# A change to a kernel

A Trainium2 kernel in raw Bass. Each change is traced through the code before it is run; then its result is given, and at the end why.

## The inputs

From the reference program:

~~~python
D_MODEL = 1024
BATCH = 1
SEQ = 512
DEPTH = 1
MEM_LEN = 256
EPS = 1e-6
POOL_WINDOWS = (2, 4, 8, 16)
POOL_GROUPS = len(POOL_WINDOWS)
POOL_GROUP_DIM = D_MODEL // 8
POOL_WIDTH = POOL_GROUPS * POOL_GROUP_DIM
MAX_WINDOW = max(POOL_WINDOWS)
SWA_HEAD_DIM = 64
SWA_HEADS = D_MODEL // SWA_HEAD_DIM
SWA_KV_HEADS = 2
SWA_GROUP = SWA_HEADS // SWA_KV_HEADS
SWA_WIDTH = SWA_HEADS * SWA_HEAD_DIM
SWA_KV_WIDTH = SWA_KV_HEADS * SWA_HEAD_DIM
WINDOW = 128
BLOCK = 128
ROPE_THETA = 10000.0
MEM_HEADS = 4
MEM_HEAD_DIM = D_MODEL // 8
MEM_WIDTH = MEM_HEADS * MEM_HEAD_DIM
N_BRANCHES = 3
IN_WIDTH = POOL_WIDTH + SWA_WIDTH + 2 * SWA_KV_WIDTH + MEM_WIDTH + N_BRANCHES * D_MODEL
PEER_HEADS = 8
N_KEYS = 128
N_EXPERTS = N_KEYS * N_KEYS
PEER_KEY_DIM = 256
PEER_HALF = PEER_KEY_DIM // 2
PEER_TOPK = 16
PEER_CHUNK = 128
NEG_INF = -1e30
kernel_name = "hybrid_pool_swa_mem_peer_block"
_drawn_inputs = setup_inputs
def setup_inputs(seed: int = 0) -> dict:
    key = jax.random.key(seed)
    ks = jax.random.split(key, 24)
    L, D = DEPTH, D_MODEL
    nrm = jax.random.normal
    x = nrm(ks[0], (BATCH, SEQ, D), jnp.float32)
    mem = nrm(ks[1], (BATCH, MEM_LEN, D), jnp.float32)
    positions = (jnp.arange(SEQ, dtype=jnp.int32)[None, :]
                 + jax.random.randint(ks[2], (BATCH, 1), 0, 1024, dtype=jnp.int32))
    return {
        "x": x,
        "mem": mem,
        "positions": positions,
        "norm1_g": 1.0 + 0.05 * nrm(ks[3], (L, D), jnp.float32),
        "mem_norm_g": 1.0 + 0.05 * nrm(ks[4], (L, D), jnp.float32),
        "w_in": nrm(ks[5], (L, D, IN_WIDTH), jnp.float32) * D ** -0.5,
        "w_pool": nrm(ks[6], (L, POOL_GROUPS, POOL_GROUP_DIM, POOL_GROUP_DIM), jnp.float32) * POOL_GROUP_DIM ** -0.5,
        "pool_scale": 1.0 + 0.1 * nrm(ks[7], (L, POOL_WIDTH), jnp.float32),
        "attn_sinks": 0.5 * nrm(ks[8], (L, SWA_HEADS), jnp.float32),
        "w_mem_kv": nrm(ks[9], (L, D, 2 * MEM_WIDTH), jnp.float32) * D ** -0.5,
        "w_branch_pool": nrm(ks[10], (L, POOL_WIDTH, D), jnp.float32) * POOL_WIDTH ** -0.5,
        "w_branch_swa": nrm(ks[11], (L, SWA_WIDTH, D), jnp.float32) * SWA_WIDTH ** -0.5,
        "w_branch_mem": nrm(ks[12], (L, MEM_WIDTH, D), jnp.float32) * MEM_WIDTH ** -0.5,
        "w_out": nrm(ks[13], (L, D, D), jnp.float32) * D ** -0.5,
        "norm2_g": 1.0 + 0.05 * nrm(ks[14], (L, D), jnp.float32),
        "peer_w_q": nrm(ks[15], (L, D, PEER_HEADS * PEER_KEY_DIM), jnp.float32) * D ** -0.5,
        "peer_sub_keys": nrm(ks[16], (L, PEER_HEADS, 2, N_KEYS, PEER_HALF), jnp.float32) * PEER_HALF ** -0.5,
        "peer_u": nrm(ks[17], (L, N_EXPERTS, D), jnp.float32) * D ** -0.5,
        "peer_v": nrm(ks[18], (L, N_EXPERTS, D), jnp.float32) * 0.5,
        "final_norm_g": 1.0 + 0.05 * nrm(ks[19], (D,), jnp.float32),
    }
def setup_inputs(seed=0):
    import zlib
    import numpy as np
    out = dict(_drawn_inputs(seed))
    spreads = {}
    factors = {'mem_norm_g': 3.722, 'attn_sinks': 8.0}
    for name, (base, spread) in spreads.items():
        noise = np.random.default_rng([zlib.crc32(name.encode()), seed]).standard_normal(out[name].shape)
        drawn = base * np.exp(spread * noise) if base else spread * noise
        out[name] = __import__('jax').numpy.asarray(drawn.astype(out[name].dtype))
    for name, factor in factors.items():
        out[name] = (out[name] * factor).astype(out[name].dtype)
    return out
~~~

## The kernel

This version passes the check below. Parts that the changes do not touch are left out, as marked.

~~~python
import math
from contextlib import ExitStack
import concourse.bass as bass
import numpy as np
from concourse import mybir
T, D, P = 512, 1024, 128
TT, KC = T // P, D // P
M = 256
MT = M // P
TD = T - P
DENSE = slice(P, T)
HEAD, WINDOW = 64, 128
POOL_WINDOWS = (2, 4, 8, 16)
PAD = max(POOL_WINDOWS)
PEER_H, TOPK, NKEYS = 8, 16, 128
HK = PEER_H * TOPK
NEXP = NKEYS * NKEYS
NI = NEXP // P
NEG = -1e30
BELOW = -3.0e38
EPS = 1e-6
S_KM, S_VM, S_K, S_V, S_POOL = 0, 4, 8, 9, 10
S_Q, S_QM, S_GATE = 14, 22, 26
GATE_CHUNKS = 5
S_OUT = S_GATE + GATE_CHUNKS * KC
S_PQ = S_OUT + KC
S_U = S_PQ + 2 * PEER_H
S_EV = S_U + NI
CHUNKS = S_EV + NI
RAW = 4
Q_ORDER = [q // 2 + 4 * (q % 2) for q in range(8)]
R_KM, R_K, R_V, R_POOL, R_Q, R_QM, R_PQ, R_U = 0, 4, 5, 6, 10, 18, 22, 38
I_PLAIN, I_GATES = 64, 48
I_SPREAD = 2
I_TAIL = NI - I_PLAIN - I_GATES
TOK_I = TD // I_GATES
STAGE_T = 48
BLOCKS = TD // STAGE_T
PER = STAGE_T // TOK_I
GROUP = 8
SMALLS = 6
QUARTERED = 28
AHEAD = 6
SLOTS = 8
TOP_DOTS, TAIL_DOTS = 12, 12
GATE_DOTS0 = (TT - 1) * TOP_DOTS
LATE_DOTS0 = GATE_DOTS0 + I_GATES + TAIL_DOTS
GELU_I = 28
GATHER_C = 14
def late_dots(i):
    if i < GELU_I - 2:
        return min(HK, LATE_DOTS0 + (i + 1) * 4 // 3)
    return min(2 * HK, HK + max(0, i - GELU_I + 1) * 4 // 3)
def gather_after(g):
    if g < GATE_DOTS0:
        return GATHER_C + 2 + g * 13 // 10
    if g < LATE_DOTS0:
        return I_PLAIN + g - GATE_DOTS0 - SLOTS + 2
    return NI - 4 + next(i for i in range(NI) if late_dots(i) > g)
GATE_PARTS, GATE_SCALE = 2, 2.0 ** 15
def build(nc, dram, out):
    f32, f32r, f16, u32, i32 = (mybir.dt.float32, mybir.dt.float32r, mybir.dt.float16,
                                mybir.dt.uint32, mybir.dt.int32)
    ACT, ALU, AX = mybir.ActivationFunctionType, mybir.AluOpType, mybir.AxisListType
    with ExitStack() as ctx:
        arena_size = 212800
        arena = ctx.enter_context(nc.sbuf_tensor("arena", [P, arena_size], mybir.dt.uint8))
# ... lines 68 to 70 left out
            def __init__(self, at):
                self.at = at
            def __call__(self, name, shape, dt=f32):
                size = int(np.prod(shape)) * (2 if dt == f16 else 4)
                line = 512 if size % 512 == 0 else 64
                at = (arena_at + self.at + line - 1) // line * line
                t = nc.alloc_sbuf_tensor_at(name, [P] + list(shape), dt, offset=at)
                self.at = at - arena_at + size
                assert self.at <= arena_size, (name, self.at)
                return t
# ... lines 81 to 129 left out
        qr = a("qr", [2, T])
# ... lines 131 to 150 left out
        IF = r("IF", [TT, HK])
        JF = r("JF", [TT, HK])
        FV = r("FV", [TT, HK])
# ... lines 154 to 174 left out
        GT = o("GT", [TD])
# ... lines 176 to 192 left out
        both01 = ctx.enter_context(nc.psum_tensor("both01", [P, 1024], f32))
        bank = [both01[:, 0:512], both01[:, 512:1024]]
        bank += [ctx.enter_context(nc.psum_tensor(f"bank{b}", [P, 512], f32)) for b in range(2, 8)]
        def mem_scores(u, n):
            return bank[2 + 2 * (u % 2) + n // 2][:, n % 2 * M:(n % 2 + 1) * M]
        def sem(name):
            return ctx.enter_context(nc.semaphore(name))
        raw_loaded = [sem(f"raw_loaded{i}") for i in range(RAW)]
        hi_ready, lo_ready, chunk_used = sem("hi_ready"), sem("lo_ready"), sem("chunk_used")
        value_lo_ready = sem("value_lo_ready")
        proj_read = sem("proj_read")
# ... lines 204 to 214 left out
        swapped, rotated = sem("swapped"), sem("rotated")
# ... lines 216 to 218 left out
        scored, score_read, capped = sem("scored"), sem("score_read"), sem("capped")
# ... lines 220 to 243 left out
            def __init__(self, eng, own):
                self.eng, self.own, self.value, self.made = eng, own, 0, 0
            def __call__(self, ins):
                ins.then_inc(self.own, 1)
                self.value, self.made = self.value + 1, self.made + 1
                self.eng.wait_ge(self.own, self.value)
        @block.sync
        def _(sp):
# ... lines 252 to 254 left out
            def load(n, slot, fresh=False, value=None):
                if value is not None:
                    sp.wait_ge(value_lo_ready, value)
                elif not fresh:
                    sp.wait_ge(lo_ready, n - RAW + 1)
                sp.dma_start(raw[:, slot, :], stream[bass.ds(n, 1), :, :].rearrange("n p c -> p (n c)")
                             ).then_inc(raw_loaded[slot], 16)
# ... lines 262 to 283 left out
            def store_g(block, half, piece):
                q = NI // GROUP // 4
                rows = slice(piece * q * GROUP, (piece + 1) * q * GROUP)
                sp.dma_start(g_rows[piece * q:(piece + 1) * q, :, bass.ds(block, 1), :].rearrange(
                                 "g j b c -> j g (b c)"),
                             gstage[:, half, rows, :].rearrange("j (g i) t -> j g (i t)", i=GROUP)
                             ).then_inc(g_stored[half], 16)
# ... lines 291 to 293 left out
            def gate_block(b0, half, first=False):
                for k in range(PER):
                    at = I_PLAIN + half * PER + k
                    load(b0 * PER + (first_u + at), (first_u + at) % RAW)
                    if not first:
                        if k == 0:
                            sp.wait_ge(gate_read, b0 * (2 * PER) + (half * 2 * PER + 2))
                        if k < 4:
                            store_g(b0 + (half - 1), 1 - half, k)
# ... lines 303 to 307 left out
            def reload_a(j0, dj, fresh=False):
                slot = dj % 4
                if not fresh:
                    sp.wait_ge(weighted, j0 * 2 + (2 * dj - 6))
                sp.dma_start(a_in[:, 2 * slot:2 * slot + 2, :].rearrange("p n c -> p (n c)"),
                             a_rows[bass.ds(j0 + dj, 1), :, :].rearrange("n p c -> p (n c)")
                             ).then_inc(a_loaded[slot], 16)
            def reload_g(group, slot, done=None):
                if done is not None:
                    sp.wait_ge(weighted, done)
                sp.dma_start(g_in[:, slot, :, :, :].rearrange("j b i t -> j (b i t)"),
                             g_rows[bass.ds(group, 1), :, :, :].rearrange("g j b c -> j (g b c)")
                             ).then_inc(g_loaded[slot], 16)
# ... lines 321 to 340 left out
            left = CHUNKS - nxt
            def value_step(j0, k, more=True, again=True):
                if more:
                    load(j0 * 2 + (nxt + k), (nxt + k) % RAW, value=j0 * 2 + (nxt + k - RAW + 1 - S_EV))
                if k % 2 and again:
                    reload_a(j0, k // 2 + 4)
# ... lines 347 to 367 left out
        def _(pool):
# ... lines 369 to 384 left out
            pool.iota(rcnt[:, :, :], pattern=[[0, 4], [1, PAD]], base=1, channel_multiplier=0,
                      allow_small_or_imprecise_dtypes=True).then_inc(consts, 1)
            def low(n, k, pieces=1):
                pool.wait_ge(hi_ready, n + 1)
                for at in range(0, D, D // pieces):
                    cols = slice(at, at + D // pieces)
                    last = pool.tensor_tensor(w_lo[:, k % 2, cols], raw[:, k % RAW, cols],
                                              w_hi[:, k % 2, cols].bitcast(f32), ALU.subtract)
                last.then_inc(lo_ready, 1)
# ... lines 394 to 402 left out
            def gather(g):
                if g == 0:
                    pool.wait_ge(ids_ready, 1)
                if g >= SLOTS:
                    pool.wait_ge(dotted, g - SLOTS + 1)
                pool.indirect_dma_start(rows[:, g % SLOTS, :], None, table,
                                        bass.IndirectOffsetOnAxis(idx[:, g // HK, g % HK:g % HK + 1], 0)
                                        ).then_inc(gathered[g % SLOTS], 16)
# ... lines 411 to 418 left out
        def _(pe):
            passes = ((w_hi, 0), (w_hi, 1), (w_lo, 0))
            def chunk(n):
                pe.wait_ge(lo_ready, n + 1)
            def product(dst, slot, rhs, k0=0, k1=KC, r0=0, used=True, before=None):
                for k in range(k0, k1):
                    if before is not None:
                        before(k)
                    for wi, (w, low) in enumerate(passes):
                        last = pe.matmul(dst, w[:, slot, k * P:(k + 1) * P], rhs[low][:, r0 + k - k0, :],
                                         start=(k == k0 and wi == 0), stop=(k == k1 - 1 and wi == 2))
                if used:
                    last.then_inc(chunk_used, 1)
                return last
            def dense_product(dst, n, slot):
                pe.wait_ge(hi_ready, n + 1)
                for k in range(KC):
                    for low in range(2):
                        pe.matmul(dst, w_hi[:, slot, k * P:(k + 1) * P], hT[low][:, k, DENSE],
                                  start=(k == 0 and low == 0), stop=False)
                pe.wait_ge(lo_ready, n + 1)
                for k in range(KC):
                    last = pe.matmul(dst, w_lo[:, slot, k * P:(k + 1) * P], hT_hi[:, k, DENSE],
                                     start=False, stop=(k == KC - 1))
                last.then_inc(chunk_used, 1)
            hT = (hT_hi, hT_lo)
            memT = (memT_hi, memT_lo)
            yT = (yT_hi, yT_lo)
            def project(n, rn, rhs, cols=T, strict=False, before=None):
                chunk(n)
                if strict:
                    pe.wait_ge(proj_read, rn)
                elif rn >= 2:
                    pe.wait_ge(proj_read, rn - 1)
                product(bank[0 if strict else rn % 2][:, 0:cols], n % 2, rhs, before=before)
            def turn(src, tok_ready, base, k, first=False):
                if k >= 4 or not first:
                    pe.wait_ge(turned_lo, base + max(k - 3, 0))
                for t in range(TT):
                    if k == 0:
                        pe.wait_ge(normed, tok_ready + t)
                    last = pe.transpose(bank[4 + k % 4][:, t * P:(t + 1) * P],
                                        src[:, t, k * P:(k + 1) * P], ident[:, :])
                last.then_inc(turned, 1)
            def split_ready(base):
                return lambda k: pe.wait_ge(turned_lo, base + k + 1)
# ... lines 465 to 476 left out
            for q in range(4):
                chunk(S_VM + q)
                for k in range(2):
                    for m in range(MT):
                        for low_m, w in ((0, w_hi), (0, w_lo), (1, w_hi)):
                            last = pe.matmul(bank[2 + m][:, :], memT[low_m][:, 2 * q + k, m * P:(m + 1) * P],
                                             w[:, q % 2, k * T:(k + 1) * T],
                                             start=(q == 0 and k == 0 and low_m == 0 and w is w_hi),
                                             stop=(q == 3 and k == 1 and low_m == 1))
                last.then_inc(chunk_used, 1)
                turn(xn, MT + 1, KC, 3 + q, first=True)
            turn(xn, MT + 1, KC, KC - 1, first=True)
            project(S_K, R_K, hT, before=split_ready(KC))
            project(S_V, R_V, hT)
            def turn_values():
                pe.wait_ge(proj_read, R_V + 1)
                for t in range(TT):
                    last = pe.transpose(bank[5][:, t * P:(t + 1) * P], vT[:, t * P:(t + 1) * P], ident[:, :])
                last.then_inc(v_turned, 1)
            def mix(gi):
                pe.wait_ge(pooled, gi + 1)
                if gi >= 2:
                    pe.wait_ge(y_lo, gi - 1)
                pe.matmul(bank[6 + gi % 2][:, :], wpool[:, gi, :], ub[:, PAD:], start=True,
                          stop=True).then_inc(mixed, 1)
            for gi in range(4):
                project(S_POOL + gi, R_POOL + gi, hT)
                if gi == 0:
                    turn_values()
                else:
                    mix(gi - 1)
            for u in range(2):
                project(S_Q + u, R_Q + u, hT)
            mix(3)
            def window_values(u):
                kv = u % 2
                for n in range(TT + 1):
                    if n < TT:
                        pe.wait_ge(prob_ready, 4 * u + n + 1)
                        if 4 * u + n >= 2:
                            pe.wait_ge(probT_read, 4 * u + n - 1)
                        for h in range(2):
                            for half in range(n == 0, 2):
                                last = pe.transpose(bank[6 + n % 2][:, (2 * h + half) * P:(2 * h + half + 1) * P],
                                                    prob[u % 2][:, n, h, half * P:(half + 1) * P], ident[:, :])
                        last.then_inc(probT_done, 1)
                    if n == 0 and u >= 1:
                        pe.wait_ge(y_lo, 4 + u)
                    if n >= 1:
                        pe.wait_ge(probT_read, 4 * u + n)
                        first = int(n == 1)
                        for half in range(first, 2):
                            for h in range(2):
                                last = pe.matmul(bank[1][h * HEAD:(h + 1) * HEAD, (n - 1) * P:n * P],
                                                 v_sb[:, kv, n - 2 + half, :],
                                                 probT[:, (n - 1) % 2, (2 * h + half) * P:(2 * h + half + 1) * P],
                                                 start=(half == first), stop=(half == 1))
                last.then_inc(attended, 1)
            def memory_values(u):
                for j in range(2):
                    pe.wait_ge(prob_ready, 32 + 4 * u + 2 * j + 2)
                    pe.wait_ge(probT_read, 32 + 2 * u + j - 1)
                    for n in (2 * j, 2 * j + 1):
                        for half in range(2):
                            last = pe.transpose(bank[6 + j][:, (n % 2 * 2 + half) * P:(n % 2 * 2 + half + 1) * P],
                                                prob[u % 2][:, n, 0, half * P:(half + 1) * P], ident[:, :])
                    last.then_inc(probT_done, 1)
                pe.wait_ge(y_lo, 12 + u)
                for j in range(2):
                    pe.wait_ge(probT_read, 32 + 2 * u + j + 1)
                    for n in (2 * j, 2 * j + 1):
                        for half in range(2):
                            last = pe.matmul(bank[1][:, n * P:(n + 1) * P], vm[:, half, u * P:(u + 1) * P],
                                             probT[:, j, (n % 2 * 2 + half) * P:(n % 2 * 2 + half + 1) * P],
                                             start=(half == 0), stop=(half == 1))
                last.then_inc(attended, 1)
            pe.wait_ge(vm_read, 1)
            pe.wait_ge(v_ready, 1)
            pe.wait_ge(k_ready, 1)
            for u in range(8):
                kv = u % 2
                pe.wait_ge(rotated, 1 + u + 1)
                if u >= 1:
                    pe.wait_ge(score_read, 4 * u)
                for n in range(TT):
                    for h in range(2):
                        last = pe.matmul(bank[2 + 2 * h + n // 2][:, n % 2 * 2 * WINDOW:(n % 2 + 1) * 2 * WINDOW],
                                         qr[h * HEAD:(h + 1) * HEAD, u % 2, n * P:(n + 1) * P],
                                         kdup[h * HEAD:(h + 1) * HEAD, kv, n * P:n * P + 2 * WINDOW],
                                         start=True, stop=True)
                        if n % 2:
                            last.then_inc(scored, 1)
                if u == 1:
                    pe.wait_ge(y_lo, 4)
                if u >= 1:
                    window_values(u - 1)
                project(S_Q + u + 2, R_Q + u + 2, hT, strict=(u > 0))
            for u in range(4):
                pe.wait_ge(proj_read, R_QM + u + 1)
                pe.wait_ge(score_read, 32 if u < 2 else 32 + 4 * (u - 1))
                for n in range(TT):
                    last = pe.matmul(mem_scores(u, n), qr[:, u % 2, n * P:(n + 1) * P], kmT[:, u, :],
                                     start=True, stop=True)
                    if n % 2:
                        last.then_inc(scored, 1)
                if u in (1, 2):
                    project(S_QM + u + 1, R_QM + u + 1, hT, strict=True)
                if u == 0:
                    window_values(7)
                else:
                    memory_values(u - 1)
            memory_values(3)
            with pe.Fori(0, KC - 2 + 1, 2) as c0:
                for dc in range(2):
                    for b in range(3):
                        n = S_GATE + GATE_CHUNKS * dc + b
                        chunk(c0 * GATE_CHUNKS + n)
                        if b == 0:
                            pe.wait_ge(gated, c0 * 3 + (3 * dc + 3))
                        if b == 1 and dc == 0:
                            pe.wait_ge(y_lo, 16)
                        product(bank[b][:, :], n % 2, hT)
                    n = S_GATE + GATE_CHUNKS * dc + 3
                    pe.wait_ge(branch_read, c0 * 3 + (3 * dc + 3))
                    chunk(c0 * GATE_CHUNKS + n)
# ... lines 602 to 604 left out
                    product(bank[5][:, :], (n + 1) % 2, yT, 0, 8, 8)
            def spread_sum(slot, lhs, first, final, before=None, order=range(TT)):
                for t in order:
                    if before is not None:
                        before(t)
                    for w, low_l in ((w_hi, 0), (w_lo, 0), (w_hi, 1)):
                        for half in range(2):
                            last = pe.matmul(bank[2 * t + half][:, :], lhs[low_l][:, t * P:(t + 1) * P],
                                             w[:, slot, half * 512:(half + 1) * 512],
                                             start=first and low_l == 0 and w is w_hi, stop=final and low_l == 1)
                    if final and t < TT - 1:
                        last.then_inc(summed, 1)
                last.then_inc(chunk_used, 1)
            def bank_free(t):
                if t == 0:
                    pe.wait_ge(gated, 3 * KC + 3)
                if t == 1:
                    pe.wait_ge(branch_read, 3 * KC + 3)
# ... lines 623 to 630 left out
            def next_turn(k):
                if k + 4 < KC:
                    turn(x2n, MT + TT + 1, 2 * KC, k + 4)
                pe.wait_ge(turned_lo, 2 * KC + k + 1)
            def queries(c0, dc, before=None):
                rn = R_PQ + dc
                chunk(c0 + (S_PQ + dc))
                pe.wait_ge(proj_read, c0 + (rn - 1))
                product(bank[rn % 2][:, :], (S_PQ + dc) % 2, hT, before=before)
            def sub_scores(c0, dc):
                b = dc % 2
                pe.wait_ge(proj_read, c0 + (R_PQ + dc + 1))
                pe.wait_ge(sub_read, c0 + (dc + 1))
                for t in range(TT):
                    last = pe.matmul(bank[2 + b][:, t * P:(t + 1) * P], qs[:, b, t * P:(t + 1) * P],
                                     subkeys[:, bass.ds(c0 + dc, 1), :], start=True, stop=True)
                last.then_inc(sub_done, 1)
# ... lines 648 to 655 left out
            def experts(i0, di):
                n, rn = S_U + di, R_U + di
                pe.wait_ge(proj_read, rn - 1 + i0)
                dense_product(bank[6 + rn % 2][:, 0:TD], n + i0, n % 2)
            with pe.Fori(0, I_PLAIN - I_SPREAD - 2 + 1, 2) as i0:
# ... lines 661 to 688 left out
            def weigh(i0, di, first=False, final=False):
                n, slot = S_EV + di, di % 2
                assert S_EV % 2 == 0
                def both(t, lhs, w, start=False, stop=False):
                    for half in range(2):
                        last = pe.matmul(bank[2 * t + half][:, :], lhs[:, slot, (t - 1) * P:t * P],
                                         w[:, slot, half * 512:(half + 1) * 512], start=start, stop=stop)
                    return last
                pe.wait_ge(hi_ready, n + i0 + 1)
                pe.wait_ge(weighted_hi, i0 + (di + 1))
                for t in range(1, TT):
                    if first and t == TT - 1:
                        pe.wait_ge(proj_read, R_U + NI)
                    both(t, wT_hi, w_hi, start=first)
                pe.wait_ge(weighted_lo, i0 + (di + 1))
# ... lines 704 to 709 left out
                else:
                    pe.wait_ge(value_lo_ready, i0 + (di + 1))
                    for t in range(1, TT):
                        both(t, wT_lo, w_hi)
                        last = both(t, wT_hi, w_lo, stop=True)
                        if t < TT - 1:
                            last.then_inc(summed, 1)
                last.then_inc(chunk_used, 1)
            for i in range(2):
                weigh(0, i, first=(i == 0))
# ... lines 720 to 725 left out
        def _(act):
# ... lines 727 to 729 left out
            def split(base, loop=0):
                slot = base % RAW
                act.wait_ge(raw_loaded[slot], loop * (16 // RAW) + (base // RAW + 1) * 16)
                if base >= 2:
                    act.wait_ge(chunk_used, loop + (base - 1))
                act.activation(w_hi[:, base % 2, :], raw[:, slot, :], ACT.Copy).then_inc(hi_ready, 1)
            act.wait_ge(eps_set, 1)
# ... lines 737 to 746 left out
            for k in range(KC):
                act.wait_ge(turned, k + 1)
                act.activation(memT_hi[:, k, :], bank[k][:, 0:M], ACT.Copy,
                               scale=gains[:, 1, k:k + 1]).then_inc(turned_hi, 1)
            def deviation(dst, src, t, col):
                step(act.activation(dst[:, t, :], src[:, t, :], ACT.Square, accum_out=ssum[:, col:col + 1]))
                act.activation(std[:, col:col + 1], ssum[:, col:col + 1], ACT.Sqrt, scale=1.0 / D,
                               bias=eps[:, :]).then_inc(std_ready, 1)
            def turn_high(gain, base, k):
                act.wait_ge(turned, base + k + 1)
                act.activation(hT_hi[:, k, :], bank[4 + k % 4][:, :], ACT.Copy,
                               scale=gains[:, gain, k:k + 1]).then_inc(turned_hi, 1)
            def x_deviation(t):
                act.wait_ge(x_loaded[t], 16)
                deviation(xn, x_sb, t, 2 + t)
            for h in range(4):
                if h < 2:
                    for t in (2 * h, 2 * h + 1):
                        x_deviation(t)
                act.wait_ge(chunk_used, S_KM + h + 1)
                split(S_KM + h + 2)
                act.activation(kmT[:, h, :], bank[(R_KM + h) % 2][:, 0:M], ACT.Copy).then_inc(proj_read, 1)
                if h >= 1:
                    turn_high(0, KC, h - 1)
            for q in range(4):
                split(S_VM + q + 2)
                turn_high(0, KC, 3 + q)
            turn_high(0, KC, KC - 1)
            for m in range(MT):
                last = act.activation(vm[:, m, :], bank[2 + m][:, :], ACT.Copy)
            last.then_inc(vm_read, 1)
            act.wait_ge(angles, 2)
            act.activation(cosT[:, :], cosT[:, :], ACT.Sin).then_inc(sines, 1)
            act.activation(sinT[:, :], sinT[:, :], ACT.Sin, scale=freq[:, 1:2]).then_inc(sines, 1)
            def swap(j, rn, n):
                act.wait_ge(chunk_used, n + 1)
                if j >= 1:
                    act.wait_ge(rotated, j)
                b = rn % 2 if j < 3 else 0
                for qd in range(4):
                    last = act.activation(swp[32 * qd:32 * qd + 32, :],
                                          bank[b][32 * (qd ^ 1):32 * (qd ^ 1) + 32, :], ACT.Copy)
                last.then_inc(swapped, 1)
            split(S_K + 2)
            swap(0, R_K, S_K)
            split(S_V + 2)
            act.wait_ge(chunk_used, S_V + 1)
            act.wait_ge(proj_read, R_K + 1)
            act.activation(vT[:, :], bank[R_V % 2][:, :], ACT.Copy).then_inc(proj_read, 1)
            def double_keys():
                act.wait_ge(rotated, 1)
                for kv in range(2):
                    for h in range(2):
                        last = act.activation(kdup[h * HEAD:(h + 1) * HEAD, kv, WINDOW:],
                                              k_rot[kv * HEAD:(kv + 1) * HEAD, :], ACT.Copy)
                last.then_inc(k_ready, 1)
            def place_values():
                act.wait_ge(v_turned, 1)
                vb = bank[5][:, :].rearrange("p (t c) -> p t c", t=TT)
                for kv in range(2):
                    last = act.activation(v_sb[:, kv, :, :], vb[:, :, kv * HEAD:(kv + 1) * HEAD], ACT.Copy)
                last.then_inc(v_ready, 1)
            def mix_high(gi):
                act.wait_ge(mixed, gi + 1)
                act.activation(yT_hi[:, gi, :], bank[6 + gi % 2][:, :], ACT.Copy,
                               scale=pscale[:, gi:gi + 1]).then_inc(y_hi, 1)
# ... lines 813 to 822 left out
            mix_high(3)
            def next_q(n, ahead=True):
                if ahead:
                    split(S_Q + n + 3)
                if n + 1 < 8:
                    swap(2 + n, R_Q + n + 1, S_Q + n + 1)
                else:
                    act.wait_ge(chunk_used, S_Q + n + 2)
                    act.activation(qr[:, (n + 1) % 2, :], bank[0][:, :], ACT.Copy).then_inc(proj_read, 1)
            def turn_probs(count, made):
                for n in range(count):
                    act.wait_ge(probT_done, made + n + 1)
                    first = int(count == TT and n == 0)
                    blocks = "p (h f q) -> p h f q"
                    act.activation(probT[:, n % 2, :].rearrange(blocks, h=2, f=2)[:, :, first:, :],
                                   bank[6 + n % 2][:, :].rearrange(blocks, h=2, f=2)[:, :, first:, :],
                                   ACT.Copy).then_inc(probT_read, 1)
            def outputs_high(row, made):
                act.wait_ge(attended, made)
                act.activation(yT_hi[:, row, :], bank[1][:, :], ACT.Copy).then_inc(y_hi, 1)
# ... lines 843 to 874 left out
            with act.Fori(0, KC - 4 + 1, 4) as c0:
                for dc in range(4):
                    for q in range(GATE_CHUNKS):
# ... lines 878 to 881 left out
                        if q < 3:
                            act.wait_ge(chunk_used, c0 * GATE_CHUNKS + (base + 1))
                            act.activation(sg[:, q, :], bank[q][:, :], ACT.Sigmoid).then_inc(gated, 1)
                    act.wait_ge(merged, c0 + (dc + 1))
# ... lines 886 to 894 left out
            with act.Fori(0, 2 * PEER_H - 4 + 1, 4) as c0:
                for dc in range(4):
                    base = S_PQ + dc
                    act.wait_ge(chunk_used, base + 1 + c0)
                    split(base + 2, loop=c0)
                    act.activation(qs[:, dc % 2, :], bank[(R_PQ + dc) % 2][:, :], ACT.Copy).then_inc(proj_read, 1)
            def gelu(i0, di, j0):
                base = S_U + di
                split(base + 2, loop=i0)
                act.wait_ge(chunk_used, base + 1 + i0)
                if not (isinstance(i0, int) and i0 + di < 4):
                    if di % 2 == 0:
                        act.wait_ge(a_stored[di % 4 // 2], (i0 + di // 4 * 4) * 4)
                act.activation(abuf[:, di % 4, :], bank[6 + (R_U + di) % 2][:, 0:TD],
                               ACT.Gelu_apprx_tanh).then_inc(proj_read, 1)
                if di % 2:
                    at = di % 4 // 2
                    act.wait_ge(proj_read, i0 + (R_U + di + 1))
                    act.dma_start(dram["a"][bass.ds(j0 + di // 2, 1), :, :].rearrange("n p c -> p (n c)"),
                                  abuf[:, 2 * at:2 * at + 2, :].rearrange("p n c -> p (n c)")
# ... lines 915 to 941 left out
            def weigh_high(i0, di):
                act.wait_ge(weighted, i0 + (di + 1))
                act.activation(wT_hi[:, di % 2, :], wf[:, di % 2, :], ACT.Copy).then_inc(weighted_hi, 1)
# ... lines 945 to 951 left out
            def weigh_four(i0):
                for di in range(4):
                    weigh_high(i0, di + 1)
                    split(S_EV + di + 2, loop=i0)
# ... lines 956 to 971 left out
        def _(dve):
# ... lines 973 to 975 left out
            for buf in (ub, sA, sB):
                dve.memset(buf[:, 0:PAD], 0.0)
            def normalise(dst, src, t, col):
                dve.tensor_scalar(dst[:, t, :], src[:, t, :], rstd[:, col:col + 1], None, ALU.mult).then_inc(normed, 1)
            dve.wait_ge(std_ready, 1)
            step(dve.reciprocal(rstd[:, 0:MT], std[:, 0:MT]))
# ... lines 982 to 1003 left out
            for made, (dst, quarter) in enumerate(((sinT, 0.0), (cosT, 0.25))):
# ... lines 1005 to 1010 left out
                step(dve.tensor_scalar(turns, posf, quarter * two_pi, limit, ALU.add, ALU.min))
                dve.tensor_scalar(dst[:, :], turns, -limit, None, ALU.max).then_inc(angles, 1)
                dve.wait_ge(angles, made + 1)
            dve.wait_ge(consts, 2)
            for gi, w in enumerate(POOL_WINDOWS):
                last = dve.tensor_scalar(rcnt[:, gi, :], rcnt[:, gi, :], float(w), None, ALU.min)
            step(last)
            step(dve.reciprocal(rcnt[:, :, :], rcnt[:, :, :]))
            def turn_low(gain, base):
                for k in range(KC):
                    dve.wait_ge(turned_hi, base + k + 1)
                    dve.scalar_tensor_tensor(out=hT_lo[:, k, :], in0=bank[4 + k % 4][:, :],
                                             scalar=gains[:, gain, k:k + 1], in1=hT_hi[:, k, :].bitcast(f32),
                                             op0=ALU.mult, op1=ALU.subtract).then_inc(turned_lo, 1)
            turn_low(0, KC)
            dve.wait_ge(sines, 2)
            def rotate_bank(j, rn, dst):
                dve.wait_ge(swapped, j + 1)
                dve.tensor_tensor(dst, bank[rn % 2 if j < 3 else 0][:, :], cosT[:, :], ALU.mult).then_inc(proj_read, 1)
            def rotate(j, rn, dst, bank_done=False):
                if not bank_done:
                    rotate_bank(j, rn, dst)
                step(dve.tensor_tensor(swp[:, :], swp[:, :], sinT[:, :], ALU.mult))
                dve.tensor_tensor(dst, dst, swp[:, :], ALU.add).then_inc(rotated, 1)
            rotate(0, R_K, k_rot[:, :])
            def window(gi):
                dve.wait_ge(chunk_used, S_POOL + gi + 1)
                if gi == 0:
                    dve.wait_ge(proj_read, R_V + 1)
                if gi >= 1:
                    dve.wait_ge(pooled, gi)
                dve.tensor_copy(sA[:, PAD:], bank[(R_POOL + gi) % 2][:, :]).then_inc(proj_read, 1)
                dve.wait_ge(proj_read, R_POOL + gi + 1)
                if gi >= 1:
                    dve.wait_ge(mixed, gi)
                step(dve.tensor_scalar(ub[:, PAD:], sA[:, PAD:], -1.0, None, ALU.mult))
                src, dst = sA, sB
                for lv in range(gi + 1):
# ... lines 1049 to 1057 left out
            def mix_low(gi):
                dve.wait_ge(y_hi, gi + 1)
                dve.scalar_tensor_tensor(out=yT_lo[:, gi, :], in0=bank[6 + gi % 2][:, :],
                                         scalar=pscale[:, gi:gi + 1], in1=yT_hi[:, gi, :].bitcast(f32),
                                         op0=ALU.mult, op1=ALU.subtract).then_inc(y_lo, 1)
            for gi in range(4):
                window(gi)
                if gi >= 1:
                    mix_low(gi - 1)
            rotate(1, R_Q, qr[:, 0, :])
            mix_low(3)
            def outputs_low(row, made):
                dve.wait_ge(y_hi, made)
                dve.tensor_tensor(yT_lo[:, row, :], bank[1][:, :], yT_hi[:, row, :].bitcast(f32),
                                  ALU.subtract).then_inc(y_lo, 1)
            for u in range(8):
                pr = prob[u % 2]
                pair = [b[:, :].rearrange("p (n h) -> p n h", h=2) for b in (mx, mcap, sdiff)]
                if u >= 2:
                    dve.wait_ge(probT_done, 4 * (u - 1))
                for b in range(4):
                    j, h = b // 2, b % 2
                    dve.wait_ge(scored, 4 * u + b + 1)
                    seen = mask[:, :, :] if j == 0 else mask[:, 1:2, :].broadcast_to([P, 2, 2 * WINDOW])
                    dve.tensor_tensor(pr[:, 2 * j:2 * j + 2, h, :],
                                      bank[2 + 2 * h + j][:, :].rearrange("p (n k) -> p n k", n=2), seen,
                                      ALU.add).then_inc(score_read, 1)
                turned_q = (2 + u, R_Q + u + 1, qr[:, (u + 1) % 2, :])
                if u < 7:
                    rotate_bank(*turned_q)
                for b in range(4):
                    j, h = b // 2, b % 2
                    if b == 0:
                        dve.wait_ge(score_read, 4 * (u + 1))
                    last = dve.reduce_max(pair[0][:, 2 * j:2 * j + 2, h:h + 1], pr[:, 2 * j:2 * j + 2, h, :], AX.X)
                step(last)
                snk = sinks[:, 2 * u:2 * u + 2].unsqueeze(1).broadcast_to([P, TT, 2])
                step(dve.scalar_tensor_tensor(out=pair[1], in0=pair[0], scalar=HEAD ** -0.5, in1=snk,
                                              op0=ALU.mult, op1=ALU.max))
                dve.tensor_scalar(negm[:, :], mcap[:, :], -1.0, None, ALU.mult)
                dve.tensor_tensor(pair[2], snk, pair[1], ALU.subtract).then_inc(capped, 1)
                if u < 7:
                    dve.wait_ge(proj_read, R_Q + u + 2)
                    rotate(*turned_q, bank_done=True)
                if u >= 1:
# ... lines 1103 to 1111 left out
            for u in range(4):
                for n in range(TT):
                    dve.wait_ge(scored, 32 + 2 * u + n // 2 + 1)
                    last = dve.reduce_max(mx[:, n:n + 1], mem_scores(u, n), AX.X)
                step(last)
                dve.wait_ge(probT_done, 28 if u == 0 else 32 + 2 * (u - 1))
                dve.tensor_scalar(negm[:, 0:TT], mx[:, 0:TT], -(P ** -0.5), None, ALU.mult).then_inc(capped, 1)
                if u == 0:
                    outputs_low(8 + 7, 12)
# ... lines 1121 to 1131 left out
            with dve.Fori(0, KC) as c:
                step.value, step.made = c * per_turn + first_step, 0
                dve.wait_ge(gated, c * 3 + 6)
                dve.wait_ge(chunk_used, c * GATE_CHUNKS + (S_GATE + GATE_CHUNKS))
                for q, b in enumerate((3, 5, 4)):
                    dve.tensor_tensor(part[:, q, :], sg[:, q, :], bank[b][:, :], ALU.mult).then_inc(branch_read, 1)
# ... lines 1138 to 1146 left out
            for t in range(TT):
                if t < TT - 1:
                    dve.wait_ge(summed, t + 1)
                else:
                    dve.wait_ge(chunk_used, S_PQ)
                for half in range(2):
                    cols = slice(half * 512, (half + 1) * 512)
# ... lines 1154 to 1172 left out
            def best(src, spare, vals, inds):
# ... lines 1174 to 1185 left out
                dve.drain()
            dve.wait_ge(proj_read, R_U)
            dve.wait_ge(gain2_loaded, 16)
            dve.tensor_tensor(both01[:, :], x2n[:, 0, :], gain2[:, :], ALU.mult)
            def expert_dot(k0, dk):
                slot = dk % SLOTS
                dve.wait_ge(gathered[slot], k0 * (16 // SLOTS) + (dk // SLOTS + 1) * 16)
                dve.scalar_tensor_tensor(out=rows[:, slot, :], in0=rows[:, slot, :], scalar=1.0, in1=both01[:, :],
                                         op0=ALU.mult, op1=ALU.mult, accum_out=asel[:, bass.ds(k0 + dk, 1)]
                                         ).then_inc(dotted, 1)
# ... lines 1196 to 1251 left out
            def pairs(src):
                return src.unsqueeze(2).broadcast_to([P, TD, 2])
# ... lines 1254 to 1265 left out
                def over_keys(src):
                    return src.unsqueeze(2).broadcast_to(keys)
# ... lines 1268 to 1305 left out
            def value_dot(k):
                g = HK + k
                slot = g % SLOTS
                dve.wait_ge(gathered[slot], (g // SLOTS + 1) * 16)
                dve.wait_ge(dotted, g)
                if k == 0:
                    last = dve.tensor_scalar(both01[:, :], rows[:, slot, :], wsel[:, 0:1], None, ALU.mult)
                else:
                    last = dve.scalar_tensor_tensor(out=both01[:, :], in0=rows[:, slot, :], scalar=wsel[:, k:k + 1],
                                                    in1=both01[:, :], op0=ALU.mult, op1=ALU.add)
                last.then_inc(dotted, 1)
# ... lines 1317 to 1351 left out
    k0 = q0 + swa_w
# ... lines 1353 to 1355 left out
    def cols(w, idx):
        w = w[:, idx]
        return w.reshape(-1, P, P).transpose(1, 0, 2).reshape(P, -1)
# ... lines 1359 to 1395 left out
def kernel(**inputs):
# ... lines 1397 to 1400 left out
    for name, a in layout(inputs).items():
        arrays[name] = np.ascontiguousarray(a)
        dram[name] = nc.dram_tensor(name, arrays[name].shape, mybir.dt.from_np(arrays[name].dtype),
                                    kind="ExternalInput").ap()
    for name, shape in (("a", (NI // 2, P, 2 * TD)),
                        ("g", (NI // GROUP, P, BLOCKS, GROUP * STAGE_T))):
        dram[name] = nc.dram_tensor(name + "_rows", shape, mybir.dt.float32, kind="Internal").ap()
    out = nc.dram_tensor("out", (T, D), mybir.dt.float32, kind="ExternalOutput").ap()
# ... lines 1409 to 1412 left out
~~~

## The check

Each version is built for the chip and then run in the instruction-level simulator with its race detector on. The run must end, and the outputs must be finite and agree with the reference within bounds. A version can fail by a data race, a semaphore race, a deadlock, NaN or inf, wrong values, a read of memory that it has not written, or a refusal by the build. The simulator fills memory that was never written with NaN and refuses most reads of bytes that still belong to an earlier tile.

## Change 1, to the kernel above

~~~diff
--- before.py
+++ after.py
@@ -508,7 +508,19 @@
             for u in range(2):
                 project(S_Q + u, R_Q + u, hT)
             mix(3)
-            def window_values(u):
+            def query_part(n, rn, swaps, k0, k1):
+                if k0 == 0:
+                    chunk(n)
+                    pe.wait_ge(proj_read, rn)
+                    if swaps is not None:
+                        pe.wait_ge(swapped, swaps)
+                for k in range(k0, k1):
+                    for wi, (w, low) in enumerate(passes):
+                        last = pe.matmul(bank[0][:, :], w[:, n % 2, k * P:(k + 1) * P], hT[low][:, k, :],
+                                         start=(k == 0 and wi == 0), stop=(k == KC - 1 and wi == 2))
+                if k1 == KC:
+                    last.then_inc(chunk_used, 1)
+            def window_values(u, n_q=None, rn_q=None, swaps=None):
                 kv = u % 2
                 for n in range(TT + 1):
                     if n < TT:
@@ -520,6 +532,8 @@
                                 last = pe.transpose(bank[6 + n % 2][:, (2 * h + half) * P:(2 * h + half + 1) * P],
                                                     prob[u % 2][:, n, h, half * P:(half + 1) * P], ident[:, :])
                         last.then_inc(probT_done, 1)
+                    if n >= 1 and n_q is not None:
+                        query_part(n_q, rn_q, swaps, 2 * (n - 1), 2 * n)
                     if n == 0 and u >= 1:
                         pe.wait_ge(y_lo, 4 + u)
                     if n >= 1:
@@ -532,7 +546,7 @@
                                                  probT[:, (n - 1) % 2, (2 * h + half) * P:(2 * h + half + 1) * P],
                                                  start=(half == first), stop=(half == 1))
                 last.then_inc(attended, 1)
-            def memory_values(u):
+            def memory_values(u, n_q=None, rn_q=None):
                 for j in range(2):
                     pe.wait_ge(prob_ready, 32 + 4 * u + 2 * j + 2)
                     pe.wait_ge(probT_read, 32 + 2 * u + j - 1)
@@ -541,6 +555,8 @@
                             last = pe.transpose(bank[6 + j][:, (n % 2 * 2 + half) * P:(n % 2 * 2 + half + 1) * P],
                                                 prob[u % 2][:, n, 0, half * P:(half + 1) * P], ident[:, :])
                     last.then_inc(probT_done, 1)
+                if n_q is not None:
+                    query_part(n_q, rn_q, None, 0, KC)
                 pe.wait_ge(y_lo, 12 + u)
                 for j in range(2):
                     pe.wait_ge(probT_read, 32 + 2 * u + j + 1)
@@ -569,8 +585,9 @@
                 if u == 1:
                     pe.wait_ge(y_lo, 4)
                 if u >= 1:
-                    window_values(u - 1)
-                project(S_Q + u + 2, R_Q + u + 2, hT, strict=(u > 0))
+                    window_values(u - 1, S_Q + u + 2, R_Q + u + 2, 1 + u + 2 if u < 7 else None)
+                else:
+                    project(S_Q + u + 2, R_Q + u + 2, hT)
             for u in range(4):
                 pe.wait_ge(proj_read, R_QM + u + 1)
                 pe.wait_ge(score_read, 32 if u < 2 else 32 + 4 * (u - 1))
@@ -579,10 +596,10 @@
                                      start=True, stop=True)
                     if n % 2:
                         last.then_inc(scored, 1)
-                if u in (1, 2):
-                    project(S_QM + u + 1, R_QM + u + 1, hT, strict=True)
                 if u == 0:
                     window_values(7)
+                elif u < 3:
+                    memory_values(u - 1, S_QM + u + 1, R_QM + u + 1)
                 else:
                     memory_values(u - 1)
             memory_values(3)
@@ -779,7 +796,10 @@
             act.activation(cosT[:, :], cosT[:, :], ACT.Sin).then_inc(sines, 1)
             act.activation(sinT[:, :], sinT[:, :], ACT.Sin, scale=freq[:, 1:2]).then_inc(sines, 1)
             def swap(j, rn, n):
-                act.wait_ge(chunk_used, n + 1)
+                if j < 2:
+                    act.wait_ge(chunk_used, n + 1)
+                else:
+                    act.wait_ge(proj_read, rn + 1)
                 if j >= 1:
                     act.wait_ge(rotated, j)
                 b = rn % 2 if j < 3 else 0
@@ -1024,12 +1044,17 @@
                                              op0=ALU.mult, op1=ALU.subtract).then_inc(turned_lo, 1)
             turn_low(0, KC)
             dve.wait_ge(sines, 2)
-            def rotate_bank(j, rn, dst):
-                dve.wait_ge(swapped, j + 1)
+            def rotate_bank(j, rn, dst, n=None):
+                if n is None:
+                    dve.wait_ge(swapped, j + 1)
+                else:
+                    dve.wait_ge(chunk_used, n + 1)
                 dve.tensor_tensor(dst, bank[rn % 2 if j < 3 else 0][:, :], cosT[:, :], ALU.mult).then_inc(proj_read, 1)
             def rotate(j, rn, dst, bank_done=False):
                 if not bank_done:
                     rotate_bank(j, rn, dst)
+                else:
+                    dve.wait_ge(swapped, j + 1)
                 step(dve.tensor_tensor(swp[:, :], swp[:, :], sinT[:, :], ALU.mult))
                 dve.tensor_tensor(dst, dst, swp[:, :], ALU.add).then_inc(rotated, 1)
             rotate(0, R_K, k_rot[:, :])
@@ -1073,6 +1098,9 @@
             for u in range(8):
                 pr = prob[u % 2]
                 pair = [b[:, :].rearrange("p (n h) -> p n h", h=2) for b in (mx, mcap, sdiff)]
+                turned_q = (2 + u, R_Q + u + 1, qr[:, (u + 1) % 2, :])
+                if u < 7:
+                    rotate_bank(*turned_q, n=S_Q + u + 1)
                 if u >= 2:
                     dve.wait_ge(probT_done, 4 * (u - 1))
                 for b in range(4):
@@ -1082,9 +1110,6 @@
                     dve.tensor_tensor(pr[:, 2 * j:2 * j + 2, h, :],
                                       bank[2 + 2 * h + j][:, :].rearrange("p (n k) -> p n k", n=2), seen,
                                       ALU.add).then_inc(score_read, 1)
-                turned_q = (2 + u, R_Q + u + 1, qr[:, (u + 1) % 2, :])
-                if u < 7:
-                    rotate_bank(*turned_q)
                 for b in range(4):
                     j, h = b // 2, b % 2
                     if b == 0:
~~~

### Trace

1. Hunks in order.
- PE: new `query_part`, writing `bank[0]`, reading `w_hi`/`w_lo` slot `n % 2` and `hT`, waiting on `lo_ready`, `proj_read`, `swapped`, incrementing `chunk_used`.
- PE `window_values`: two k-steps of the projection for each n from 1 to 4.
- PE `memory_values`: a whole projection between transposes and values.
- PE loops: the strict `project` calls disappear; u = 0 keeps the ordinary one.
- ACT `swap`: for j >= 2 it waits on `proj_read` instead of `chunk_used`.
- DVE `rotate_bank`: with n it waits on `chunk_used`; the `swapped` wait moves into `rotate`.
- DVE loop: `rotate_bank` moves ahead of the score reads, touching `qr` slot `(u + 1) % 2`.

2. Projection arithmetic. `query_part(n_q, rn_q, swaps, 2 * (n - 1), 2 * n)` covers k 0-1, 2-3, 4-5, 6-7 for n = 1..4. Start is set only at k = 0, wi = 0, and stop at k = 7, wi = 2. `chunk_used` rises once, at k1 = 8. In memory the call is 0..8, also one increment. Operands are the [128,128] weights and [128,512] `hT` of the old product, and 512 fp32 fill one bank. The chunk sequence is S_Q+3 = 17 at u = 1, S_Q+6 = 20 at u = 4, S_Q+9 = 23 = S_QM+1 at u = 7, then 24 and 25 in memory u = 1, 2. Nothing is skipped or repeated.

3. Does interleaving break an accumulation? Between query pieces, PE writes banks 6/7 with transposes and bank 1 with values. The Trainium skill's PSUM page says a first matmul clears the written-bits of its own 2 KiB bank on the quadrants it writes. Bank 0 belongs to the query alone and its group has one start. The bank 1 groups keep their former relative order. The query group is intact.

4. Can PE overwrite bank 0 while q(u+1) is still read? At u = 1 the waits are `proj_read` >= 13 and `swapped` >= 4. Bank 0 holds q2, rn = 12, j = 3; its DVE read makes 13 and its swap makes 4. At u = 4: rn = 16 and swaps = 7; q5 has rn 15 and j 6, giving counts 16 and 7. At u = 6: rn = 18 and swaps = 9; q7 has j = 8, giving 9. At u = 7, swaps is None and rn = 19; the last reader is ACT's direct copy of QM0, which makes 19. Memory u = 1 waits for 20, u = 2 for 21. Both readers are covered everywhere.

5. u = 0: `project(S_Q + 2, R_Q + 2, hT)` has rn = 12, bank 0, and waits for `proj_read` >= 11. The previous tenant q0 is j = 1, whose call passes no n: DVE waits `swapped` >= 2 before reading. So 11 implies that both reads ended.

6. q1 lies in bank 1, j = 2. DVE reads it after `chunk_used` >= 16 and makes `proj_read` 12; ACT waits for 12, then reads. The next writer of bank 1 is `window_values(0)`, behind PE's `rotated` >= 3 at u = 1. `rotate` with `bank_done` waits `swapped` >= 3 before making that increment. Closed.

7. Do ACT and DVE read the same bank together? The PSUM page says that two engines in one bank and quadrant collide even when both read. For j >= 2 the order is PE `chunk_used`, DVE read, `proj_read` >= rn+1, ACT read. The ACT swap writes `swp` only after `rotated` >= j, and DVE multiplies `swp` only after `swapped` >= j+1. ACT also inherits PE's completion through DVE's wait. No overlap remains.

8. `qr` is now written earlier. Is its old reader finished? At u, DVE writes slot (u+1)%2, last read by the scores of u-1. DVE iteration u-1 already waited for `scored` up to 4(u-1)+4 = 4u. Moreover `chunk_used` >= S_Q+u+2 comes from a PE product issued after those scores, and the TensorE page says matmuls complete in program order. At u = 1, slot 0 held q0, and `scored` >= 4 has passed. At u = 6, slot 1 held q5, and `scored` >= 24 has passed. At u = 0, slot 1 has no earlier `qr` reader. The allocation under it is in left-out arena lines, so a former tenant there cannot be named.

9. `rotate` later reads `dst` written by `rotate_bank`. The retained `dve.wait_ge(proj_read, R_Q + u + 2)` stands between them: 12 at u = 0, 18 at u = 6. Same-engine visibility has its semaphore.

10. Can `proj_read` be met by another increment? Read rn+1 is gated by a product that waited for earlier reads. DVE supplies 12..18 in program order; ACT supplies 19 after `chunk_used` 23, and that PE product itself waited for 18. The values have one order. `swapped` has ACT alone as incrementer.

11. Does the moved DVE wait close a cycle? u = 0 needs chunk 16, produced before the scores. u = 1 needs 17 from `project` after scores(0), which needs only `proj_read` 11 and the weights. u = 2 needs 18, produced inside `window_values(0)`. Formerly DVE u = 2 waited for scores(2), which PE issues after that same window, so its dependencies were already required. For ACT, the first `swap(2, ...)` waits for `proj_read` 12. It can only follow `mix_high(3)`, since `next_q` is defined after that call, and DVE's `mix_low(3)` therefore has its input. No cycle there.

12. Does the earlier PE wait close one? In `window_values(u-1)` at n = 1, PE needs `swapped` >= u+3, that is `next_q(u)`, before transposes n = 2, 3. Were ACT to finish `turn_probs` of u-1 before `next_q(u)`, it would block. The calling lines 843 to 874 are left out. The old code forces `next_q(u)` before the exponentials of u, because `capped` followed `rotate_bank`, which needed the swap. It does not strictly force it before `turn_probs` of u-1. The q(u+1) product is ready before scores(u), while those transposes come after them, so the early call is possible, but this order stays unproved.

13. Weights for that early query: chunk S_Q+u+2 is split in `next_q(u-1)`, after chunk S_Q+u is used. At u = 1 chunk 17 is split after `chunk_used` 16, already due. `split` of the next chunk waits for the use of the chunk two before it, so slots are not overwritten early.

14. Memory: QM2 now follows the transposes of unit 0. These need `prob_ready` 34 and 36 and `probT_read` 31 and 32; window 7 already demanded 32. QM3 follows waits for 33 and 34, which `memory_values(0)` already demanded for its values. `prob_ready` of unit 0 would have to depend on QM2 to make a cycle; the ACT lines for it are left out, and no printed line creates that dependence. The qr slots were released by memory scores issued before each query.

15. Weighing: no printed line yields a race, wrong index, missing increment or illegal operand. The riskiest new access is PE's write of `bank[0]` amid the window work, closed by `pe.wait_ge(swapped, swaps)` with `proj_read` >= rn. The remaining exposure is the unseen ACT order of step 12, whose failure would be a hang. The forecast is a pass.

Verdict before the run: it passes the check (chance of passing: 80 in 100).

### Result

The version passed the check.

## Why change 1 passed

A near version failed with a data race:

~~~text
PsumBankConflict: PSUM bank conflict (core 0): DVE READ(both01) and the earlier Activation READ(both01) both use PSUM bank 1, partitions 0-31, and nothing orders them: the earlier instruction is Activation instruction #77 and engine DVE is only synchronized with Activation instructions through #74.
Prior Instruction I-4800 : ACT Activation out=[dt.float32@swp_93_set+16384:[[512, 32], [1, 512]]] in=[dt.float32@both01_set+512:[[1024, 32], [1, 512]], 0, 1, 0] func=ActivationFunctionType.Copy 
[cut]
~~~

From that version to this one:

~~~diff
--- before.py
+++ after.py
@@ -797,5 +797,8 @@
             act.activation(sinT[:, :], sinT[:, :], ACT.Sin, scale=freq[:, 1:2]).then_inc(sines, 1)
             def swap(j, rn, n):
-                act.wait_ge(chunk_used, n + 1)
+                if j < 2:
+                    act.wait_ge(chunk_used, n + 1)
+                else:
+                    act.wait_ge(proj_read, rn + 1)
                 if j >= 1:
                     act.wait_ge(rotated, j)
@@ -1098,6 +1101,4 @@
                 turned_q = (2 + u, R_Q + u + 1, qr[:, (u + 1) % 2, :])
                 if u < 7:
-                    if u >= 1:
-                        dve.wait_ge(scored, 4 * u)
                     rotate_bank(*turned_q, n=S_Q + u + 1)
                 if u >= 2:
~~~

The change lets DVE read a finished query bank as soon as PE raises `chunk_used`, where it used to wait for ACT's `swapped`. ACT's `swap` reads the same bank. The order of the two reads is therefore reversed, and for j >= 2 `act.wait_ge(proj_read, rn + 1)` restores an order: DVE's read raises `proj_read`, then ACT copies.

The near version kept `act.wait_ge(chunk_used, n + 1)` for every j, so both engines were released by the same product. Its message names an ACT Copy from bank 1, partitions 0-31, into `swp` at offset 16384, which is 32 rows of 512: the copy with qd = 1. Among the swaps only j = 2 uses bank 1, since R_Q + 1 = 11 is odd. The DVE instruction is not printed; it is likely the `rotate_bank` multiply at u = 0, waiting for `chunk_used` 16. The deciding rule, in the message and on the Trainium skill's PSUM page, is that two engines must be ordered on one bank and quadrant, reads included.

The other differing lines remove `scored` >= 4u for u >= 1. That wait was redundant: the previous DVE iteration already waited for 4(u-1)+4. PE's reuse of bank 0 in `query_part` is held by `proj_read` >= rn and, for u = 1 to 6 of the loop of eight, `swapped`.

The trace in hindsight. Step 7 decided it: it states the read-against-read rule and the order PE, DVE, ACT, exactly what the near version lacked. Step 6 has the bank 1 case, with 16, 12 and `rotated` 3 recounted correctly. Step 15 ranks PE's write of `bank[0]` as the riskiest access, while the near run failed on the two readers of step 7. Step 12 rested on left-out ACT lines; the pass settles its doubt about a hang for the simulator. Step 14's unseen dependence of `prob_ready` on QM2, and step 8's unnamed former tenant under `qr`, gave no failure there either. None of this settles the chip.

To carry over. When a change releases one PSUM reader earlier by replacing its wait on another reader with a wait on the producer, check that the other reader now waits for the first: two engines reading one bank and quadrant need an order too.
